# A change to a kernel

A Trainium2 kernel in Tile. Each change is traced through the code before it is run; then its result is given, and at the end why.

## The inputs

From the reference program:

~~~python
D_MODEL = 1024
BATCH = 1
SEQ = 512
DEPTH = 2
HALF = D_MODEL // 2
HGRN_HEADS = 4
HGRN_DIM = HALF // HGRN_HEADS
HGRN_CHUNK = 64
FOX_HEADS = 8
FOX_DIM = HALF // FOX_HEADS
LRU_WIDTH = HALF
LRU_BLOCKS = 8
LRU_BLOCK_DIM = LRU_WIDTH // LRU_BLOCKS
LRU_C = 8.0
CONV_WIDTH = 4
SB_HEADS = 8
SB_DIM = HALF // SB_HEADS
Q_BLOCK = 128
D_FF = -(-8 * D_MODEL // (3 * 256)) * 256
N_EVEN = (DEPTH + 1) // 2
N_ODD = DEPTH // 2
ALPHA = (2 * DEPTH) ** 0.25
BETA = (8 * DEPTH) ** -0.25
EVEN_IN = 7 * HALF + FOX_HEADS
ODD_IN = 2 * LRU_WIDTH + 3 * HALF
EPS = 1e-5
MLA_HEADS = 4
MLA_Q_LORA = 384
MLA_KV_LORA = 256
MLA_NOPE_DIM = 128
MLA_ROPE_DIM = 64
MLA_V_DIM = 128
MLA_WIDTH = MLA_HEADS * MLA_V_DIM
ROPE_THETA = 10000.0
MLSTM_HEADS = 4
MLSTM_HEAD_DIM = 64
MLSTM_WIDTH = MLSTM_HEADS * MLSTM_HEAD_DIM
MLSTM_CONV = 5
MLSTM_CHUNK = 64
FNET_GROUPS = 4
FNET_GROUP_DIM = 64
FNET_WIDTH = FNET_GROUPS * FNET_GROUP_DIM
MIX_WIDTH = MLA_WIDTH + MLSTM_WIDTH + FNET_WIDTH
def setup_inputs(seed=0):
    out = dict(first_inputs(seed))
    for name, value in second_inputs(seed + 1).items():
        if name != "x":
            out[name + "_2"] = value
    return out
def setup_inputs(seed=0):
    import zlib
    import numpy as np
    out = dict(_drawn_inputs(seed))
    spreads = {}
    factors = {'ev_fox_bf': 200.0,
     'hgrn_lb': 5.236,
     'ev_hgrn_norm_g': 8.0,
     'od_conv_b': 2.778,
     'od_gate_a_b': 8.0,
     'od_gate_x_b': 8.0,
     'ffn1_norm_2': 4.626,
     'mix_norm_2': 2.941,
     'mla_q_norm_2': 8.0,
     'mla_kv_norm_2': 8.0,
     'mlstm_conv_b_2': 3.094,
     'mlstm_i_bias_2': 8.0,
     'mlstm_head_norm_2': 22.623,
     'mlstm_skip_2': 8.0,
     'fnet_b_2': 14.085,
     'ffn2_norm_2': 6.132,
     'ple_gate_norm_2': 27.598,
     'ple_post_norm_2': 19.202,
     'final_norm_2': 21.867}
    for name, (base, spread) in spreads.items():
        noise = np.random.default_rng([zlib.crc32(name.encode()), seed]).standard_normal(out[name].shape)
        drawn = base * np.exp(spread * noise) if base else spread * noise
        out[name] = __import__('jax').numpy.asarray(drawn.astype(out[name].dtype))
    for name, factor in factors.items():
        out[name] = (out[name] * factor).astype(out[name].dtype)
    return out
~~~

## The kernel

This version passes the check below. Parts that the changes do not touch are left out, as marked.

~~~python
# ... lines 1 to 4 stand in the diff
from concourse import mybir
from concourse._compat import with_exitstack
F32 = mybir.dt.float32
F32R = mybir.dt.float32r
BF16 = mybir.dt.bfloat16
U8 = mybir.dt.uint8
I32 = mybir.dt.int32
AF = mybir.ActivationFunctionType
ALU = mybir.AluOpType
AX = mybir.AxisListType
S = 512
# ... lines 16 to 19 left out
ALPHA = 4.0 ** 0.25
EPS1 = 1e-5
EPS2 = 1e-6
MAGIC = 12582912.0
LEVELS = (64, 32, 16, 8, 4, 2, 1)
TMP = {"fa": 2, "ft": 2, "fh": 2, "sq": 2, "sqa": 1, "rsa": 1, "rsrow": 2}
def _t_units(w, kts):
# ... lines 27 to 29 left out
    for mt in range(m // 128):
        k0 = 0
        for n in kts:
            out.append(a[mt, :, k0:k0 + n, :].reshape(128, n * 128))
            k0 += n
    return out
def _v_units(w, per):
    k, n = w.shape
    a = w.reshape(k // 128, 128, n).transpose(1, 0, 2)
    return [a[:, i:i + per, :].reshape(128, per * n) for i in range(0, k // 128, per)]
def _cols(v):
    v = np.asarray(v)
    lead = int(np.prod(v.shape[:-1])) if v.ndim > 1 else 1
    return v.reshape(lead, v.shape[-1] // 128, 128).transpose(2, 0, 1).reshape(128, -1)
# ... lines 44 to 50 left out
def pack_weights(x):
    units = {}
    def put(name, lst):
        for i, u in enumerate(lst):
            units[(name, i)] = u
    w = x["ev_w_in"][0]
    sec = [w[:, i * 512:(i + 1) * 512] for i in range(7)]
    for n, i in (("qa", 0), ("fa", 1), ("ga", 3), ("qb", 4), ("kb", 5)):
        put(n, _t_units(sec[i], (8,)))
    put("ia", _v_units(sec[2], 2))
    put("vb", _v_units(sec[6], 2))
    fb = w[:, 3584:3592].reshape(8, 128, 8).transpose(1, 0, 2).reshape(128, 64)
    put("fb", [fb])
    put("ev_oa", _t_units(x["ev_w_out"][0][:512], (4,)))
# ... lines 65 to 131 left out
    return where, np.ascontiguousarray(np.concatenate(list(parts.values()), axis=1))
def pack_blocks(x):
    parts = {"ga": _pair_blocks(x["od_gate_a_w"][0]), "gx": _pair_blocks(x["od_gate_x_w"][0])}
# ... lines 135 to 142 left out
    return where, np.ascontiguousarray(np.concatenate(list(parts.values()), axis=1))
def make_consts():
# ... lines 145 to 147 left out
    c["ident"] = (p == f)
# ... lines 149 to 152 left out
    c["fox"] = np.where(f > p, NEG, 0.0)
    for m in LEVELS:
        blk = (p // (2 * m)) == (f // (2 * m))
        c[f"L{m}"] = blk & ((p // m) % 2 == 0) & ((f // m) % 2 == 1)
# ... lines 157 to 160 left out
    c["dup"] = (p >= 64) & (p - 64 == (f % 64))
# ... lines 162 to 173 left out
    arr = np.concatenate([np.asarray(a, np.float32) for a in c.values()], axis=1)
    s = np.arange(512)
    ang = 2.0 * np.pi * ((s[:, None] * s[None, :]) % 512) / 512.0
    sc = 1.0 / np.sqrt(512.0 * 64.0)
    dft = np.concatenate([np.cos(ang[:256, :257]) * sc, np.sin(ang[:256, 1:256]) * sc], axis=1)
    dft = dft.reshape(2, 128, 512).transpose(1, 0, 2).reshape(128, 1024)
    alt = np.tile(np.where(np.arange(257) % 2 == 0, sc, -sc), (128, 1))
    dft = np.concatenate([dft, alt], axis=1)
    return where, np.ascontiguousarray(arr), np.ascontiguousarray(dft.astype(np.float32))
class K:
    def __init__(self, ctx, tc, aps, wwhere, swhere, bwhere, cwhere, debug=None):
        self.ctx, self.tc, self.nc = ctx, tc, tc.nc
        self.aps, self.ww, self.sw, self.bw, self.cw = aps, wwhere, swhere, bwhere, cwhere
        self.debug = debug
        E = ctx.enter_context
        P = lambda name, bufs: E(tc.tile_pool(name=name, bufs=bufs))
        self.const = P("const", 1)
        self.res = P("res", 1)
        self.wraw = P("wraw", 4)
        self.whl = P("whl", 3)
        self.tmp = P("tmp", 1)
        self.mm = E(tc.tile_pool(name="mm", bufs=3, space=bass.MemoryType.PSUM))
        self.pss = E(tc.tile_pool(name="ps", bufs=2, space=bass.MemoryType.PSUM))
        self.pa = E(tc.tile_pool(name="pa", bufs=2, space=bass.MemoryType.PSUM))
        self.pc = E(tc.tile_pool(name="pc", bufs=1, space=bass.MemoryType.PSUM))
    def sc(self, name, i=0, n=1):
        o, _ = self.sw[name]
        return self.smalls[:, o + i:o + i + n]
    def cn(self, name):
        return self.cts[name]
    def load_consts(self, pool, names):
        o = self.cw[names[0]][0]
        n = sum(self.cw[k][1] for k in names)
        t = pool.tile([128, n], F32, name="c_" + names[0])
        self.nc.gpsimd.dma_start(t, self.aps["consts"][:, o:o + n])
        for k in names:
            a, m = self.cw[k]
            self.cts[k] = t[:, a - o:a - o + m]
        return t
    def as_bf16(self, pool, name):
        src = self.cn(name)
        t = pool.tile([128, src.shape[-1]], BF16, name="b_" + name)
        self.nc.vector.tensor_copy(t, src)
        return t
# ... lines 218 to 223 stand in the diff
        return self.tmp.tile([128, S], F32, tag=tag, name=tag, bufs=TMP[tag])
    def tap(self, name, ap):
        if self.debug is not None and name in self.debug:
            self.nc.sync.dma_start(self.debug[name], ap)
    def setup(self):
        nc, tc = self.nc, self.tc
        xT = self.aps["x"]
        self.h = [self.res.tile([128, S], F32, name=f"h{i}") for i in range(8)]
        self.xh = [self.res.tile([128, S], F32R, name=f"xh{i}") for i in range(8)]
        self.xl = [self.res.tile([128, S], F32R, name=f"xl{i}") for i in range(8)]
# ... lines 234 to 236 left out
        self.smalls = self.const.tile([128, n], F32, name="smalls")
        nc.scalar.dma_start(self.smalls, self.aps["smalls"])
        self.cts = {}
        self.load_consts(self.const, ["ident", "selneg", "inv", "sgn"])
# ... lines 241 to 248 stand in the diff
        nc.vector.memset(self.onesD, 1.0 / D)
        self.identb = self.const.tile([128, 128], BF16, name="identb")
        nc.vector.tensor_copy(self.identb, self.ident)
        self.selb = self.const.tile([128, 8], BF16, name="selb")
        nc.vector.tensor_copy(self.selb, self.cn("selneg"))
    def split(self, src, hi, lo, scale=None):
        nc = self.nc
        if scale is None:
            nc.scalar.copy(hi, src)
            nc.vector.tensor_tensor(lo, src, hi.bitcast(F32), op=ALU.subtract)
        else:
            nc.scalar.activation(hi, src, AF.Copy, scale=scale)
# ... lines 261 to 268 stand in the diff
                nc.scalar.copy(st[e][r], src[r])
            else:
                nc.scalar.activation(st[e][r], src[r], AF.Copy, scale=scale)
        for e in range(2):
            r = slice(64 * e, 64 * e + 64)
            if scale is None:
                nc.vector.tensor_tensor(lo[r], src[r], st[e][r].bitcast(F32), op=ALU.subtract)
            else:
                nc.vector.scalar_tensor_tensor(lo[r], src[r], scale, st[e][r].bitcast(F32), op0=ALU.mult, op1=ALU.subtract)
        for e in range(2):
            r, o = slice(64 * e, 64 * e + 64), slice(64 - 64 * e, 128 - 64 * e)
            nc.gpsimd.dma_start(st[e][o], (st[e] if dup else lo)[r])
        return st, lo
    def wunit(self, name, i):
        off, n = self.ww[(name, i)]
        raw = self.wraw.tile([128, 1024], F32, tag="raw", name="raw")
        self.nc.sync.dma_start(raw[:, :n], self.aps["w"][off:off + 128 * n].rearrange("(p n) -> p n", p=128))
        hi = self.whl.tile([128, 1024], F32R, tag="whi", name="whi")
        lo = self.whl.tile([128, 1024], F32R, tag="wlo", name="wlo")
# ... lines 288 to 294 stand in the diff
        i = k = 0
        for idx, nk in units:
            hi, lo = self.wunit(name, idx)
            for j in range(nk):
                wh, wl = hi[:, j * m:(j + 1) * m], lo[:, j * m:(j + 1) * m]
                for w, x in ((wh, rhs[k][0]), (wh, rhs[k][1]), (wl, rhs[k][0])):
# ... lines 301 to 308 stand in the diff
        for u in range(nunits):
            hi, lo = self.wunit(name, u)
            for tb in range(4):
                for j in range(per):
                    k = u * per + j
                    sl = slice(tb * 128, (tb + 1) * 128)
                    wh, wl = hi[:, j * width:(j + 1) * width], lo[:, j * width:(j + 1) * width]
# ... lines 316 to 322 stand in the diff
        nc.vector.tensor_tensor(tmp, y, y, op=ALU.mult)
        nc.vector.scalar_tensor_tensor(tmp, tmp, -0.5, v, op0=ALU.mult, op1=ALU.mult)
        nc.vector.scalar_tensor_tensor(dst, tmp, 1.5, y, op0=ALU.add, op1=ALU.mult)
    def rows_from_sq(self, parts, denom, eps):
        nc = self.nc
        ps = self.ps("c")
        ones = self.onesD if denom == D else self.ones
        for i, q in enumerate(parts):
            nc.tensor.matmul(ps, ones, q, start=(i == 0), stop=(i == len(parts) - 1))
        v = self.t("rsa")
        nc.vector.tensor_scalar(v, ps, 1.0 if denom == D else 1.0 / denom, eps, op0=ALU.mult, op1=ALU.add)
        r = self.t("rsrow")
        self.rsqrt(r, v, self.t("sq"), self.t("sqa"))
        return r
    def sumsq(self, tiles):
        nc = self.nc
        acc = self.t("sqa")
        for i, x in enumerate(tiles):
            if i == 0:
                nc.scalar.activation(acc, x, AF.Square)
                continue
            sq = self.t("sq")
            nc.scalar.activation(sq, x, AF.Square)
            if i < len(tiles) - 1:
                nc.gpsimd.tensor_tensor(acc, acc, sq, op=ALU.add)
        return [acc, sq]
    def ln_begin(self, alpha=ALPHA):
        self.ln_alpha = alpha
        self.ln_s = self.t("ft")
        self.ln_q = self.t("sqa")
        self.ln_c = self.t("ft")
        return self.ln_take
    def ln_take(self, m, ps):
        nc = self.nc
        h = self.h
        if m < 4:
# ... lines 359 to 365 left out
            nc.scalar.activation(self.ln_c, c, AF.Copy, scale=2.0)
# ... lines 367 to 377 left out
    def ln_square(self, m):
        nc = self.nc
        if m == 0:
            nc.scalar.activation(self.ln_q, self.h[m], AF.Square)
            return
        self.ln_last = self.t("sq")
        nc.scalar.activation(self.ln_last, self.h[m], AF.Square)
        if m < 7:
            nc.gpsimd.tensor_tensor(self.ln_q, self.ln_q, self.ln_last, op=ALU.add)
    def layer_norm(self, gi, scale=None):
# ... lines 388 to 392 left out
        sq = self.ps("c")
        nc.tensor.matmul(sq, self.onesD, self.ln_q, start=True, stop=False)
        nc.tensor.matmul(sq, self.onesD, self.ln_last, start=False, stop=True)
        m2 = self.t("sq")
        nc.scalar.activation(m2, mu, AF.Square)
        mus = self.t("ft")
        nc.scalar.copy(mus, mu)
        v = self.t("rsa")
        nc.vector.scalar_tensor_tensor(v, sq, EPS1, m2, op0=ALU.add, op1=ALU.subtract)
        r = self.t("rsrow")
        self.rsqrt(r, v, self.t("sq"), self.t("ft"))
        for i in range(8):
            (nc.gpsimd if i < 4 else nc.vector).tensor_tensor(h[i], h[i], mus, op=ALU.subtract)
        for i in range(8):
            y = self.t("fa")
            nc.vector.tensor_tensor(y, h[i], r, op=ALU.mult)
            g, b = self.sc("lng", gi * 8 + i), self.sc("lnb", gi * 8 + i)
            if scale is None:
                nc.scalar.activation(self.xh[i], y, AF.Identity, scale=g, bias=b)
                nc.scalar.activation(h[i], y, AF.Identity, scale=g, bias=b)
                nc.vector.tensor_tensor(self.xl[i], h[i], self.xh[i].bitcast(F32), op=ALU.subtract)
            else:
                nc.scalar.activation(h[i], y, AF.Identity, scale=g, bias=b)
    def rms_start(self, name, layer):
        for i in range(8):
            self.split(self.h[i], self.xh[i], self.xl[i], scale=self.sc(name, layer * 8 + i))
        return self.rows_from_sq(self.sumsq(self.h), D, EPS2)
    @property
    def xs(self):
        return list(zip(self.xh, self.xl))
    def ffn(self, names, rs, finish):
        nc, tc = self.nc, self.tc
        g, u, d = names
        with tc.tile_pool(name="ffn", bufs=1) as fp:
# ... lines 427 to 435 stand in the diff
                a = self.t("fa")
                if rs is not None:
                    t1 = self.t("ft")
                    nc.vector.tensor_tensor(t1, pg, rs, op=ALU.mult)
                    nc.scalar.activation(a, t1, AF.Silu)
# ... lines 441 to 443 left out
                else:
                    nc.scalar.activation(a, pg, AF.Silu)
                hp = self.t("fh")
                nc.vector.tensor_tensor(hp, a, pu, op=ALU.mult)
                self.split(hp, hh[f], hl[f])
            if finish is None:
                finish = self.ln_begin()
            for m in range(8):
                ps = self.gemm(d, ((3 * m, 8), (3 * m + 1, 8), (3 * m + 2, 6)), list(zip(hh, hl)))
                finish(m, ps)
    def res_add(self, m, ps):
        self.nc.vector.tensor_tensor(self.h[m], self.h[m], ps, op=ALU.add)
    def res_half(self, m, ps):
        t = self.t("fh")
        self.nc.scalar.activation(t, ps, AF.Copy, scale=0.5)
        self.nc.vector.tensor_tensor(self.h[m], self.h[m], t, op=ALU.add)
    def lower_bounds(self, p, w):
        nc = self.nc
        lb3 = self.sc("lb", 0, 12).rearrange("p (r t) -> p r t", r=3)
# ... lines 463 to 479 left out
    def mixer_even(self):
        nc, tc = self.nc, self.tc
        with ExitStack() as st:
            p = st.enter_context(tc.tile_pool(name="even", bufs=1))
            w = st.enter_context(tc.tile_pool(name="evenw", bufs=2))
            yh, yl = self.xh, self.xl
            lmask = p.tile([128, len(LEVELS), 128], U8, name="lmask")
            with tc.tile_pool(name="evc", bufs=1) as cp:
                self.load_consts(cp, ["fox"] + [f"L{m}" for m in LEVELS])
                foxb = self.as_bf16(p, "fox")
                for i, m in enumerate(LEVELS):
                    nc.vector.tensor_copy(lmask[:, i, :], self.cn(f"L{m}"))
            reset = p.tile([128, S], F32, name="reset")
            nc.vector.memset(reset, 1.0)
            nc.vector.memset(reset.rearrange("p (c t) -> p c t", t=128)[:, :, 0:1], 0.0)
            lb, lbc = self.lower_bounds(p, w)
            kT = p.tile([128, 4, 512], F32, tag="kT", name="kT")
            lf = p.tile([128, 4, 512], F32, tag="lf", name="lf")
            for hd in range(4):
                ps = self.gemm("fa", ((hd, 8),), self.xs)
                k, l = kT[:, hd, :], lf[:, hd, :]
                nc.scalar.activation(l, ps, AF.Sigmoid)
                nc.scalar.activation(k, ps, AF.Sigmoid, scale=-1.0)
                nc.vector.tensor_scalar(k, k, lbc[:, hd:hd + 1], None, op0=ALU.mult)
                nc.vector.tensor_scalar(l, l, lbc[:, hd:hd + 1], lb[:, hd:hd + 1], op0=ALU.mult, op1=ALU.add)
            for hd in range(4):
                nc.scalar.activation(lf[:, hd, :], lf[:, hd, :], AF.Ln)
            qT = []
            for hd in range(4):
                ps = self.gemm("qa", ((hd, 8),), self.xs)
# ... lines 510 to 568 stand in the diff
            for m in range(8):
                take(m, self.gemm("ev_ob", ((m, 4),), self.xs[4:]))
    def qk(self, sp, qs, ql, ks, r0, b):
        nc = self.nc
        n = max(256, (b + 1) * 128)
        sl = slice(b * 128, (b + 1) * 128)
        nc.tensor.matmul(sp[:, :n], qs[:, sl], ks[:, :n], start=True, stop=False)
        nc.tensor.matmul(sp[:, :n], ql[r0:r0 + 64, sl], ks[r0:r0 + 64, :n], start=False, stop=False)
    def softmax_rows(self, w, sp, n, scale):
        nc = self.nc
        mx = w.tile([128, 1], F32, name="smx", bufs=4)
# ... lines 580 to 598 stand in the diff
        idm = self.ident.rearrange("p (o s) -> p o s", o=1).to_broadcast([128, 4, 128])
        nc.vector.tensor_tensor(ST.rearrange("p (c t) -> p c t", c=4), sp.rearrange("p (c t) -> p c t", c=4), idm, op=ALU.mult)
        for i, m in enumerate(LEVELS):
            nb = S // (2 * m)
            v4 = lambda x: x.rearrange("p (n e m) -> p n e m", e=2, m=m)
            v3 = lambda x: x.rearrange("p (n m) -> p n m", m=2 * m)
            dl = self.t("fh")
            nc.vector.tensor_tensor(v3(dl), v3(b), v3(b)[:, :, m - 1:m].to_broadcast([128, nb, 2 * m]), op=ALU.subtract)
            nc.scalar.activation(v4(dl)[:, :, 0, :], v4(dl)[:, :, 0, :], AF.Exp, scale=-1.0)
            nc.scalar.activation(v4(dl)[:, :, 1, :], v4(dl)[:, :, 1, :], AF.Exp)
# ... lines 609 to 621 stand in the diff
        b3 = b.rearrange("p (c t) -> p c t", t=128)
        kd = self.t("fh")
# ... lines 624 to 648 stand in the diff
        l = self.t("fa")[:rows]
        nc.scalar.activation(l, z, AF.Abs)
# ... lines 651 to 657 stand in the diff
        b = self.t("ft")[:8]
# ... lines 659 to 672 stand in the diff
        nc.gpsimd.memset(t, 0.0)
        o, n = self.bw[name]
        src = self.aps["blocks"]
        for e in range(2):
            nc.sync.dma_start(t[64 * e:64 * e + 64, :, 64 * e:64 * e + 64], src[64 * e:64 * e + 64, o:o + n].rearrange("p (t j) -> p t j", j=64))
        return t
    def mixer_odd(self):
        nc, tc = self.nc, self.tc
        with ExitStack() as st:
            p = st.enter_context(tc.tile_pool(name="odd", bufs=1))
            w = st.enter_context(tc.tile_pool(name="oddw", bufs=2))
            yh, yl = self.xh, self.xl
            self.load_consts(p, ["sb"])
            sbb = self.as_bf16(p, "sb")
            bda = self.block_diag(p, "ga", 4)
            bdx = self.block_diag(p, "gx", 4)
            lam = self.sc("lam", 0, 4)
            e = w.tile([128, 4], F32, name="l_e")
            nc.scalar.activation(e, lam, AF.Abs)
            nc.scalar.activation(e, e, AF.Exp, scale=-1.0)
# ... lines 693 to 705 left out
            sp = w.tile([128, 4], F32, name="l_sp")
            nc.vector.tensor_scalar(sp, lam, -1.0, 0.0, op0=ALU.mult, op1=ALU.max)
            nc.vector.tensor_tensor(sp, sp, s, op=ALU.add)
            c8p = p.tile([128, 4], F32, name="c8p")
            nc.vector.tensor_scalar(c8p, sp, 8.0, None, op0=ALU.mult)
            c8n = p.tile([128, 4], F32, name="c8n")
            nc.vector.tensor_scalar(c8n, sp, -8.0, None, op0=ALU.mult)
# ... lines 713 to 715 left out
            for t in range(4):
                ps = self.gemm("xr", ((t, 8),), self.xs)
                x = self.t("ft")
                nc.scalar.copy(x, ps)
                c = xc4[:, t, :]
                nc.vector.tensor_scalar(c, x, self.sc("ocw", 3 * 4 + t), self.sc("ocb", t), op0=ALU.mult, op1=ALU.add)
                for j in range(3):
                    d = 3 - j
                    nc.vector.scalar_tensor_tensor(c[:, d:], x[:, :S - d], self.sc("ocw", j * 4 + t), c[:, d:], op0=ALU.mult, op1=ALU.add)
                xc.append(c)
            for t in range(4):
                for bd, bias, lst in ((bda, "gab", r_), (bdx, "gxb", i_)):
                    ps = self.ps("s")
                    nc.tensor.matmul(ps, bd[:, t, :], xc[t], start=True, stop=True)
                    o = i4[:, t, :] if lst is i_ else p.tile([128, S], F32, name=f"lg_{bias}{t}")
                    nc.scalar.activation(o, ps, AF.Sigmoid, bias=self.sc(bias, t))
                    lst.append(o)
            a_, u_ = [], []
            for t in range(4):
                a = p.tile([128, S], F32, name=f"la{t}")
                nc.scalar.activation(a, r_[t], AF.Exp, scale=c8n[:, t:t + 1])
                th = r_[t]
                nc.scalar.activation(th, r_[t], AF.Tanh, scale=c8p[:, t:t + 1])
                a_.append(a)
                u_.append(th)
            for t in range(4):
                dn = self.t("fh")
# ... lines 743 to 754 left out
            for pr in range(4):
                qs, ql = self.stack(w, self.gemm("qd", ((pr, 8),), self.xs), "aq", True, scale=0.125)
                ks, _ = self.stack(w, self.gemm("kd", ((pr, 8),), self.xs), "ak", False)
                o = self.ps("c")
                for e in range(2):
                    hd = 2 * pr + e
                    r0 = 64 * e
                    pt = p.tile([128, 4, 512], F32, tag=("xc4", "i4")[e], name="spt")
                    for b in range(4):
                        n = (b + 1) * 128
                        sp = self.ps("s")
# ... lines 766 to 775 left out
                        tp = self.ps("a")
# ... lines 777 to 781 left out
                yd.append(p.tile([128, S], F32, name=f"yd{pr}"))
# ... lines 783 to 843 left out
    def rope(self, dst, x, swapped):
        nc = self.nc
        t = self.t("fa")
        nc.vector.tensor_tensor(t, swapped, self.sinT, op=ALU.mult)
        nc.vector.tensor_tensor(dst, x, self.cosT, op=ALU.mult)
# ... lines 849 to 857 left out
    def mixer2(self, i):
        nc, tc = self.nc, self.tc
        with ExitStack() as st:
# ... lines 861 to 876 left out
            tp = self.ps("a")
# ... lines 878 to 890 left out
            with tc.tile_pool(name="mla", bufs=1, side="right") as mp:
                with tc.tile_pool(name="mlstm", bufs=1) as sp:
                    gcol, rows = self.mlstm_gates(sp, i, krx)
                    kT = self.mlstm_maps(sp, i, mx, xc)
                    kv = self.mla_maps(p, mp, i, krx, cq, ckv)
                    self.mlstm_heads(sp, i, mx, kT, mvf, xc, mfb, gcol, rows, mo)
                with tc.tile_pool(name="fnet", bufs=1) as fp:
                    self.mla(mp, i, *kv)
                    self.fnet(fp, i, fin)
            ya = [(xh[k], xl[k]) for k in (5, 6, 7, 4)]
# ... lines 901 to 904 left out
    def mlstm_gates(self, pool, i, krx):
# ... lines 906 to 909 left out
        with self.tc.tile_pool(name="gates", bufs=1) as p:
            lf = p.tile([8, S], F32, name="glf")
# ... lines 912 to 914 left out
            for d in range(2):
# ... lines 916 to 927 left out
                for b in (0, 1, 2, 3) if d == 0 else (3, 2, 1, 0):
                    sl = slice(b * 128, (b + 1) * 128)
# ... lines 930 to 938 left out
                for s in range(4):
                    run = None
                    for tb in range(s, 4) if d == 0 else range(s, -1, -1):
                        sl = slice(tb * 128, (tb + 1) * 128)
# ... lines 943 to 952 left out
            tp = self.ps("a")
# ... lines 954 to 959 left out
    def mlstm_maps(self, p, i, mx, xc):
# ... lines 961 to 963 left out
        kT = []
# ... lines 965 to 977 left out
    def mlstm_heads(self, p, i, qT, kT, mv, xc, mfb, gcols, rows, mo):
# ... lines 979 to 983 left out
        with self.tc.tile_pool(name="mheads", bufs=1) as w:
            for h in range(4):
                r0 = 64 * (h % 2)
                A = [[None] * 4, [None] * 4]
                for s in range(4):
                    sp = self.ps("s")
                    nc.tensor.matmul(sp, kT[h // 2][r0:r0 + 64, s * 128:(s + 1) * 128], qT[h // 2][r0:r0 + 64, :], start=True, stop=True)
                    for d in range(2):
                        lo, hi = (s * 128, S) if d == 0 else (0, (s + 1) * 128)
# ... lines 993 to 1004 left out
                for d in range(2):
                    o = self.ps("c")
                    for tb in range(4):
                        ss = list(range(0, tb + 1)) if d == 0 else list(range(tb, 4))
                        for j, s in enumerate(ss):
                            a, lo = A[d][s]
# ... lines 1011 to 1025 left out
    def mlstm_finish(self, w, i, t, hm, xc, mo):
        nc = self.nc
        hp = hm[:, :, 2 * t:2 * t + 2, :]
        sq = self.t("fa").rearrange("p (t h c) -> p t h c", t=4, h=2)
# ... lines 1030 to 1036 left out
        tp = self.ps("a")
        for tb in range(4):
            nc.tensor.transpose(tp[:, tb * 128:(tb + 1) * 128], hn[:, tb, :, :].rearrange("p h c -> p (h c)"), self.ident)
        x = self.t("fa")
        nc.scalar.activation(x, tp, AF.Copy, scale=self.sc("mlstm_head_norm", i * 2 + t))
# ... lines 1042 to 1045 left out
    def mla_maps(self, cp, p, i, krx, cq, ckv):
# ... lines 1047 to 1057 left out
        nc.tensor.matmul(kd, self.cn("dup")[64:128, :], krx[64:128, :], start=True, stop=True)
        ks = self.acc()
# ... lines 1060 to 1083 left out
        ps = self.gemm_v(f"ukv{i}", 1, 2, 512, xk)
        for tb in range(4):
            nc.scalar.copy(v[:, tb, :], ps[tb])
        return qn, qr, kn, kr, v
    def mla(self, p, i, qn, qr, kn, kr, v):
        nc, tc = self.nc, self.tc
        scale = 192.0 ** -0.5
        with tc.tile_pool(name="mlaw", bufs=2, side="right") as w:
            for h in range(4):
                r0 = 64 * (h % 2)
                pt = w.tile([128, 4, 512], F32, name="mpt", bufs=1)
                for b in range(4):
                    sl = slice(b * 128, (b + 1) * 128)
                    sp = self.ps("s")
                    nc.tensor.matmul(sp, qn[h][:, sl], kn[h], start=True, stop=False)
                    nc.tensor.matmul(sp, qr[h // 2][r0:r0 + 64, sl], kr[r0:r0 + 64, :], start=False, stop=True)
                    pn = self.softmax_rows(w, sp, S, scale)
                    tp = self.ps("a")
# ... lines 1102 to 1111 left out
    def fnet(self, p, i, fin):
# ... lines 1113 to 1117 left out
        tab, alt = dft[:, :1024].rearrange("p (b s) -> p b s", b=2), dft[:, 1024:]
        for t in range(2):
# ... lines 1120 to 1122 left out
            for a in range(2):
                f = self.t("fh")[:, :256]
                nc.vector.tensor_tensor(f[:, 1:256], z[:, 1:256], z[:, 257:512][:, ::-1], op=(ALU.add, ALU.subtract)[a])
                if a == 0:
                    nc.scalar.copy(f[:, 0:1], z[:, 0:1])
# ... lines 1128 to 1131 left out
            abs_ = p.tile([128, 4, 128], F32, name="f_ab", bufs=2)
            nc.scalar.copy(abs_, ab.rearrange("p (k c) -> p k c", c=128))
            m = p.tile([128, 1], F32, name="f_m", bufs=2)
            nc.vector.tensor_copy(m, mid[:, 0:1])
            eo = self.acc()
            for o, n, k in ((0, 257, 0), (257, 255, 2)):
                for b in range(2):
                    nc.tensor.matmul(eo[:, o:o + n], abs_[:, k + b, :], tab[:, b, o:o + n], start=(b == 0), stop=(b == 1))
            e = self.t("fa")[:, :257]
            nc.vector.scalar_tensor_tensor(e, alt, m, eo[:, :257], op0=ALU.mult, op1=ALU.add)
            y = self.t("ft")
            nc.scalar.copy(y[:, 0:257:256], e[:, 0:257:256])
            nc.vector.tensor_tensor(y[:, 1:256], e[:, 1:256], eo[:, 257:], op=ALU.subtract)
            nc.vector.tensor_tensor(y[:, 257:][:, ::-1], e[:, 1:256], eo[:, 257:], op=ALU.add)
            ps = self.acc()
            nc.tensor.matmul(ps, bdw[:, t, :], y, start=True, stop=True)
            z = self.t("fa")
            nc.vector.tensor_scalar(z, ps, self.sc("fnet_b", i * 2 + t), None, op0=ALU.add)
            self.tap(f"yf{i}{t}", z)
            k = (7, 4)[t]
            self.split(z, self.xh[k], self.xl[k])
    def ple(self, i):
        nc, tc = self.nc, self.tc
        with tc.tile_pool(name="ple", bufs=1) as p:
            ph, pl = [], []
            for k in range(2):
# ... lines 1158 to 1161 left out
                self.split(x, a, b)
                ph.append(a)
                pl.append(b)
            e = []
            for m in range(8):
                ps = self.gemm(f"plep{i}", ((m, 2),), list(zip(ph, pl)))
                t = p.tile([128, S], F32, name=f"e{m}")
                nc.scalar.copy(t, ps)
                e.append(t)
            re = self.rows_from_sq(self.sumsq(e), D, EPS2)
            for m in range(8):
                nc.vector.scalar_tensor_tensor(e[m], e[m], self.sc("ple_post_norm", i * 8 + m), re, op0=ALU.mult, op1=ALU.mult)
            rs = self.rms_start("ple_gate_norm", i)
            for m in range(8):
                ps = self.gemm(f"pleg{i}", ((m, 8),), self.xs)
# ... lines 1177 to 1181 left out
    def final(self, out):
        nc = self.nc
        r = self.rows_from_sq(self.sumsq(self.h), D, EPS2)
        for i in range(8):
            y = self.t("fa")
            nc.vector.scalar_tensor_tensor(y, self.h[i], self.sc("fin_norm", i), r, op0=ALU.mult, op1=ALU.mult)
            nc.sync.dma_start(out[i * 128:(i + 1) * 128, :], y)
    def taph(self, name):
        if self.debug is not None and name in self.debug:
            for i in range(8):
                self.nc.sync.dma_start(self.debug[name][i * 128:(i + 1) * 128, :], self.h[i])
    def run(self, out, stages=99):
        self.setup()
# ... lines 1195 to 1200 stand in the diff
            self.layer_norm(2 * l + 1, None if l == 0 else "rms")
            self.taph(f"ln{l}b")
        for i in range(2):
            rs = self.rms_start("ffn1_norm", i)
# ... lines 1205 to 1214 left out
def _turns(e):
    from fractions import Fraction
# ... lines 1217 to 1220 left out
def prepare(inputs):
    x = {k: np.asarray(v) for k, v in inputs.items()}
    ww, units, total = pack_weights(x)
    flat = np.empty(total, np.float32)
    for k, u in units.items():
# ... lines 1226 to 1242 left out
def kernel_body(ctx, tc, aps, wheres, out, debug=None):
    k = K(ctx, tc, aps, *wheres, debug=debug)
    k.run(out)
def kernel(**inputs):
    import concourse.bacc as _bacc
    from concourse.bass_utils import run_bass_kernel_spmd as _run
# ... lines 1249 to 1259 left out
~~~

## The check

Each version is built for the chip and then run in the instruction-level simulator with its race detector on. The run must end, and the outputs must be finite and agree with the reference within bounds. A version can fail by a data race, a semaphore race, a deadlock, NaN or inf, wrong values, a read of memory that it has not written, or a refusal by the build. The simulator fills memory that was never written with NaN and refuses most reads of bytes that still belong to an earlier tile. Tile gives a tile its slot at its first write; tiles of one tag take their slots in the order in which the code first writes them, while other ready work may be reordered; a deadlock over slots is found when the kernel is built.

## Change 1, to the kernel above

~~~diff
--- before.py
+++ after.py
@@ -1,4 +1,5 @@
 from contextlib import ExitStack
+from itertools import chain
 import numpy as np
 import concourse.bass as bass
 import concourse.tile as tile
@@ -218,6 +219,8 @@
     def acc(self):
         return self.mm.tile([128, S], F32, tag="mm", name="mm")
     def ps(self, which):
+        if which == "m":
+            return self.acc()
         pool = {"s": self.pss, "a": self.pa, "c": self.pc}[which]
         return pool.tile([128, S], F32, tag="p" + which, name="p" + which)
     def t(self, tag):
@@ -241,8 +244,6 @@
         for i in range(8):
             self.split(self.h[i], self.xh[i], self.xl[i])
         self.ident = self.cn("ident")
-        self.cosT = self.res.tile([128, S], F32, name="cosT")
-        self.sinT = self.res.tile([128, S], F32, name="sinT")
         self.ones = self.const.tile([128, 128], F32, name="ones")
         nc.vector.memset(self.ones, 1.0)
         self.onesD = self.const.tile([128, 128], F32, name="onesD")
@@ -261,8 +262,8 @@
             nc.vector.scalar_tensor_tensor(lo, src, scale, hi.bitcast(F32), op0=ALU.mult, op1=ALU.subtract)
     def stack(self, w, src, tag, dup, scale=None):
         nc = self.nc
-        st = [w.tile([128, S], F32R, name=f"{tag}{e}") for e in range(2)]
-        lo = w.tile([128, S], F32R, name=f"{tag}l") if dup else self.t("fh").bitcast(F32R)
+        st = [w.tile([128, S], F32R, name=f"{tag}{e}", bufs=2) for e in range(2)]
+        lo = w.tile([128, S], F32R, name=f"{tag}l", bufs=2) if dup else self.t("fh").bitcast(F32R)
         for e in range(2):
             r = slice(64 * e, 64 * e + 64)
             if scale is None:
@@ -288,7 +289,7 @@
         self.nc.scalar.copy(hi[:, :n], raw[:, :n])
         self.nc.vector.tensor_tensor(lo[:, :n], raw[:, :n], hi[:, :n].bitcast(F32), op=ALU.subtract)
         return hi, lo
-    def gemm(self, name, units, rhs, m=128, ps=None):
+    def gemm_steps(self, name, units, rhs, m=128, ps=None):
         nc = self.nc
         ps = self.acc() if ps is None else ps
         n = 3 * len(rhs)
@@ -301,8 +302,10 @@
                     nc.tensor.matmul(ps[:m, :], w, x, start=(i == 0), stop=(i == n - 1))
                     i += 1
                 k += 1
+                if k < len(rhs):
+                    yield
         return ps
-    def gemm_v(self, name, nunits, per, width, lhs):
+    def gemm_v_steps(self, name, nunits, per, width, lhs):
         nc = self.nc
         ps = [self.acc() for _ in range(3)] + [self.ps("c")]
         nk = len(lhs)
@@ -316,7 +319,22 @@
                     xh, xl = lhs[k][0][:, sl], lhs[k][1][:, sl]
                     for i, (a, b) in enumerate(((xh, wh), (xh, wl), (xl, wh))):
                         nc.tensor.matmul(ps[tb][:, :width], a, b, start=(k == 0 and i == 0), stop=(k == nk - 1 and i == 2))
+                    yield
         return ps
+    @staticmethod
+    def finish(steps):
+        while True:
+            try:
+                next(steps)
+            except StopIteration as e:
+                return e.value
+    def gemm(self, *a, **k):
+        return self.finish(self.gemm_steps(*a, **k))
+    def gemm_v(self, *a, **k):
+        return self.finish(self.gemm_v_steps(*a, **k))
+    def stack_steps(self, w, name, i, tag, dup, scale=None):
+        ps = yield from self.gemm_steps(name, ((i, 8),), self.xs)
+        return self.stack(w, ps, tag, dup, scale)
     def rsqrt(self, dst, v, y, tmp):
         nc = self.nc
         nc.scalar.activation(y, v, AF.Abs_reciprocal_sqrt)
@@ -427,9 +445,9 @@
             hh = [fp.tile([128, S], F32R, name=f"hh{i}") for i in range(NF)]
             hl = [fp.tile([128, S], F32R, name=f"hl{i}") for i in range(NF)]
             for f in range(NF):
-                if g == "a_g0" and f == 2:
+                if g == "a_g1" and f == 2:
                     self.rope_tables()
-                if g == "a_g1" and f == 8:
+                if g == "a_g1" and f == 16:
                     self.rope_sines()
                 pg = self.gemm(g, ((f, 8),), self.xs)
                 pu = self.gemm(u, ((f, 8),), self.xs, ps=self.ps("s"))
@@ -510,59 +528,55 @@
                 q = p.tile([128, S], F32, name=f"qT{hd}")
                 nc.scalar.copy(q, ps)
                 qT.append(q)
-            va = p.tile([128, 4, 512], F32, name="va")
-            ps = self.gemm_v("ia", 4, 2, 512, self.xs)
-            for tb in range(4):
-                nc.scalar.copy(va[:, tb, :], ps[tb])
-            for hd in range(4):
-                self.hgrn_head(p, w, hd, qT[hd], kT[:, hd, :], lf[:, hd, :], va, reset, lmask)
-            psf = self.gemm("fb", ((0, 8),), self.xs, m=8)
-            c3 = self.fox_decay(p, psf)
-            vb = p.tile([128, 4, 512], F32, name="vb")
-            ps = self.gemm_v("vb", 4, 2, 512, self.xs)
-            for tb in range(4):
-                nc.scalar.copy(vb[:, tb, :], ps[tb])
-            yb = []
-            for pr in range(4):
-                qs, ql = self.stack(w, self.gemm("qb", ((pr, 8),), self.xs), "aq", True, scale=0.125)
-                ks, _ = self.stack(w, self.gemm("kb", ((pr, 8),), self.xs), "ak", False)
-                o = self.ps("c")
-                for e in range(2):
-                    hd = 2 * pr + e
-                    r0 = 64 * e
-                    pt = p.tile([128, 4, 512], F32, tag=("kT", "lf")[e], name="fpt")
-                    for b in range(4):
-                        n = (b + 1) * 128
-                        sp = self.ps("s")
-                        self.qk(sp, qs[e], ql, ks[e], r0, b)
-                        nc.tensor.matmul(sp[:, :n], self.selb[0:96, hd:hd + 1].to_broadcast([96, 128]), c3[0:96, :n], start=False, stop=False)
-                        nc.tensor.matmul(sp[:, b * 128:n], self.identb, foxb, start=False, stop=True)
-                        pn = self.softmax_rows(w, sp, n, 1.0)
-                        tp = self.ps("a")
-                        for kk in range(b + 1):
-                            nc.tensor.transpose(tp[:, kk * 128:(kk + 1) * 128], pn[:, kk * 128:(kk + 1) * 128], self.ident)
-                        nc.scalar.copy(pt[:, 0:b + 1, b * 128:n], tp[:, :n].rearrange("p (k q) -> p k q", q=128))
-                    for kk in range(4):
-                        nc.tensor.matmul(o[r0:r0 + 64, kk * 128:], vb[:, kk, hd * 64:(hd + 1) * 64], pt[:, kk, kk * 128:], start=(kk == 0), stop=(kk == 3))
-                yb.append(p.tile([128, S], F32, name=f"yb{pr}"))
-                nc.vector.tensor_copy(yb[pr], o)
-                self.tap(f"yb{pr}", yb[pr])
-            for hd in range(4):
-                ps = self.gemm("ga", ((hd, 8),), self.xs)
-                g = self.t("fa")
-                nc.scalar.activation(g, ps, AF.Silu)
-                o = qT[hd]
-                sq = self.t("sq")
-                nc.scalar.activation(sq, o, AF.Square)
-                r = self.rows_from_sq([sq], 128, EPS1)
-                nc.vector.scalar_tensor_tensor(o, o, self.sc("hng"), r, op0=ALU.mult, op1=ALU.mult)
-                nc.vector.tensor_tensor(o, o, g, op=ALU.mult)
-                self.tap(f"ya{hd}", o)
-            for hd in range(4):
-                self.split(qT[hd], yh[hd], yl[hd])
-            for m in range(8):
-                ps = self.gemm("ev_oa", ((m, 4),), self.xs[:4])
-                nc.vector.scalar_tensor_tensor(self.h[m], self.h[m], ALPHA, ps, op0=ALU.mult, op1=ALU.add)
+            with tc.manual_schedule(engines={mybir.EngineType.PE}):
+                va = p.tile([128, 4, 512], F32, name="va")
+                vb = p.tile([128, 4, 512], F32, name="vb")
+                c3 = p.tile([128, S], BF16, name="c3")
+                yb = [p.tile([128, S], F32, name=f"yb{pr}") for pr in range(4)]
+                prep = {}
+                def values(name, v):
+                    ps = yield from self.gemm_v_steps(name, 4, 2, 512, self.xs)
+                    for tb in range(4):
+                        nc.scalar.copy(v[:, tb, :], ps[tb])
+                def decay():
+                    psf = yield from self.gemm_steps("fb", ((0, 8),), self.xs, m=8)
+                    self.fox_decay(c3, psf)
+                def pair(pr):
+                    q = yield from self.stack_steps(w, "qb", pr, "aq", True, scale=0.125)
+                    k = yield from self.stack_steps(w, "kb", pr, "ak", False)
+                    prep[pr] = q, k
+                def heads(hds, banks):
+                    for hd in hds:
+                        yield from self.hgrn_head(w, hd, qT[hd], kT[:, hd, :], lf[:, hd, :], va, reset, lmask, banks)
+                def gate(hd):
+                    ps = yield from self.gemm_steps("ga", ((hd, 8),), self.xs)
+                    g = self.t("fa")
+                    nc.scalar.activation(g, ps, AF.Silu)
+                    o = qT[hd]
+                    sq = self.t("sq")
+                    nc.scalar.activation(sq, o, AF.Square)
+                    r = self.rows_from_sq([sq], 128, EPS1)
+                    nc.vector.scalar_tensor_tensor(o, o, self.sc("hng"), r, op0=ALU.mult, op1=ALU.mult)
+                    nc.vector.tensor_tensor(o, o, g, op=ALU.mult)
+                    self.tap(f"ya{hd}", o)
+                def first_out():
+                    for hd in range(4):
+                        self.split(qT[hd], yh[hd], yl[hd])
+                    for m in range(8):
+                        ps = yield from self.gemm_steps("ev_oa", ((m, 4),), self.xs[:4])
+                        nc.vector.scalar_tensor_tensor(self.h[m], self.h[m], ALPHA, ps, op0=ALU.mult, op1=ALU.add)
+                        yield
+                hs = heads((0, 1), ("s", "a"))
+                for n, _ in enumerate(chain(values("ia", va), decay(), values("vb", vb), pair(0))):
+                    if n % 4 == 3:
+                        next(hs, None)
+                for _ in hs:
+                    pass
+                hs = heads((2, 3), ("m", "c"))
+                fill = chain(pair(1), gate(0), pair(2), gate(1), pair(3), gate(2), gate(3), first_out())
+                self.pipeline(self.fox_steps(w, prep, vb, c3, foxb, yb), 32, 2, hs, fill, 3)
+                for _ in fill:
+                    pass
             for pr in range(4):
                 self.split(yb[pr], yh[4 + pr], yl[4 + pr])
             take = self.ln_begin(1.0)
@@ -580,19 +594,19 @@
         nc.vector.tensor_reduce(mx, sp[:, :n], axis=AX.X, op=ALU.max)
         nm = w.tile([128, 1], F32, name="snm", bufs=4)
         nc.vector.tensor_scalar(nm, mx, -scale, None, op0=ALU.mult)
-        e = w.tile([128, S], F32, name="sme")
+        e = w.tile([128, S], F32, name="sme", bufs=3)
         sm = w.tile([128, 1], F32, name="ssm", bufs=4)
         nc.scalar.activation(e[:, :n], sp[:, :n], AF.Exp, bias=nm, scale=scale, accum_out=sm)
         rc = w.tile([128, 1], F32, name="src", bufs=4)
         nc.vector.reciprocal(rc, sm)
         nc.gpsimd.tensor_scalar(e[:, :n], e[:, :n], rc, None, op0=ALU.mult)
         return e
-    def hgrn_head(self, p, w, hd, q, k, lf, va, reset, lmask):
+    def hgrn_head(self, w, hd, q, k, lf, va, reset, lmask, banks):
         nc = self.nc
         b = lf
         nc.vector.tensor_tensor_scan(b, reset, lf, 0.0, op0=ALU.mult, op1=ALU.add)
-        ST = w.tile([128, S], F32, name="hg_st", bufs=1)
-        sp = self.ps("s")
+        ST = self.t("rsa")
+        sp = self.ps(banks[0])
         for c in range(4):
             sl = slice(c * 128, (c + 1) * 128)
             nc.tensor.matmul(sp[:, sl], k[:, sl], q[:, sl], start=True, stop=True)
@@ -609,13 +623,15 @@
             x = self.t("ft")
             nc.gpsimd.tensor_tensor(v4(x)[:, :, 0, :], v4(dl)[:, :, 0, :], v4(k)[:, :, 0, :], op=ALU.mult)
             nc.vector.tensor_tensor(v4(x)[:, :, 1, :], v4(dl)[:, :, 1, :], v4(q)[:, :, 1, :], op=ALU.mult)
-            sp = self.ps("s")
+            yield
+            sp = self.ps(banks[0])
             for c in range(4):
                 sl = slice(c * 128, (c + 1) * 128)
                 nc.tensor.matmul(sp[:, sl], x[:, sl], x[:, sl], start=True, stop=True)
             mk = lmask[:, i:i + 1, :].to_broadcast([128, 4, 128])
             nc.vector.copy_predicated(ST.rearrange("p (c t) -> p c t", c=4), mk, sp.rearrange("p (c t) -> p c t", c=4))
-        eb = w.tile([128, S], F32, name="hg_eb", bufs=1)
+        yield
+        eb = self.t("sqa")
         nc.scalar.activation(eb, b, AF.Exp)
         qd = self.t("ft")
         nc.vector.tensor_tensor(qd, q, eb, op=ALU.mult)
@@ -624,25 +640,28 @@
         nc.vector.tensor_tensor(kd.rearrange("p (c t) -> p c t", t=128), b3, b3[:, :, 127:128].to_broadcast([128, 4, 128]), op=ALU.subtract)
         nc.scalar.activation(kd, kd, AF.Exp, scale=-1.0)
         nc.gpsimd.tensor_tensor(kd, kd, k, op=ALU.mult)
-        tp = self.ps("a")
+        tp = self.ps(banks[1])
         for c in range(3):
             nc.tensor.transpose(tp[:, c * 128:(c + 1) * 128], kd[:, c * 128:(c + 1) * 128], self.ident)
         kt = w.tile([128, 384], F32, name="hg_kt", bufs=1)
         nc.scalar.copy(kt, tp[:, :384])
-        up = self.ps("a")
+        yield
+        up = self.ps(banks[1])
         for c in range(3):
             nc.tensor.matmul(up[:, c * 128:(c + 1) * 128], kt[:, c * 128:(c + 1) * 128], va[:, c, hd * 128:(hd + 1) * 128], start=True, stop=True)
         st = w.tile([128, 3, 128], F32, name="hg_S", bufs=1)
         nc.vector.tensor_copy(st[:, 0, :], up[:, 0:128])
         for c in (1, 2):
             nc.vector.scalar_tensor_tensor(st[:, c, :], st[:, c - 1, :], eb[:, c * 128 + 127:c * 128 + 128], up[:, c * 128:(c + 1) * 128], op0=ALU.mult, op1=ALU.add)
-        o = self.ps("c")
+        yield
+        o = self.ps(banks[1])
         for c in range(4):
             sl = slice(c * 128, (c + 1) * 128)
             nc.tensor.matmul(o[:, sl], va[:, c, hd * 128:(hd + 1) * 128], ST[:, sl], start=True, stop=(c == 0))
             if c:
                 nc.tensor.matmul(o[:, sl], st[:, c - 1, :], qd[:, sl], start=False, stop=True)
         nc.vector.tensor_copy(q, o)
+        yield
     def log_sigmoid_rows(self, z, x, bias, rows):
         nc = self.nc
         nc.vector.tensor_scalar(z, x, bias, None, op0=ALU.add)
@@ -651,7 +670,7 @@
         nc.scalar.activation(l, l, AF.Exp, scale=-1.0)
         nc.scalar.activation(l, l, AF.Ln, bias=1.0)
         nc.vector.scalar_tensor_tensor(z, z, 0.0, l, op0=ALU.min, op1=ALU.subtract)
-    def fox_decay(self, p, psf):
+    def fox_decay(self, c3, psf):
         nc = self.nc
         z = self.t("fh")[:8]
         self.log_sigmoid_rows(z, psf[:8, :], self.sc("bf")[:8], 8)
@@ -659,14 +678,64 @@
         nc.vector.memset(b, 1.0)
         c = self.t("fa")[:8]
         nc.vector.tensor_tensor_scan(c, b, z, 0.0, op0=ALU.mult, op1=ALU.add)
-        c3 = p.tile([128, S], BF16, name="c3")
         nc.vector.memset(c3, 0.0)
         for i in range(3):
             nc.vector.tensor_copy(c3[32 * i:32 * i + 8, :], c)
             if i < 2:
                 nc.vector.tensor_copy(b, c3[32 * i:32 * i + 8, :])
                 nc.vector.tensor_tensor(c, c, b, op=ALU.subtract)
-        return c3
+    @staticmethod
+    def pipeline(steps, n, lead, side, fill, per):
+        first, second, third = steps
+        for j in range(n + lead + 1):
+            if j < n:
+                first(j, fill)
+            next(side, None)
+            for _ in range(per):
+                next(fill, None)
+            if 0 <= j - lead < n:
+                second(j - lead)
+            if 0 <= j - lead - 1 < n:
+                third(j - lead - 1)
+    def fox_steps(self, w, prep, vb, c3, foxb, yb):
+        nc = self.nc
+        live = {}
+        def first(j, fill):
+            pr, e, b = j // 8, j // 4 % 2, j % 4
+            while pr not in prep:
+                next(fill)
+            (qs, ql), (ks, _) = prep[pr]
+            n = (b + 1) * 128
+            sp = self.ps("s")
+            self.qk(sp, qs[e], ql, ks[e], 64 * e, b)
+            hd = 2 * pr + e
+            nc.tensor.matmul(sp[:, :n], self.selb[0:96, hd:hd + 1].to_broadcast([96, 128]), c3[0:96, :n], start=False, stop=False)
+            nc.tensor.matmul(sp[:, b * 128:n], self.identb, foxb, start=False, stop=True)
+            live[j] = self.softmax_rows(w, sp, n, 1.0)
+        def second(j):
+            b = j % 4
+            live[j] = self.transposed(w, live[j], b + 1)
+        def third(j):
+            pr, e, b = j // 8, j // 4 % 2, j % 4
+            self.weighted(yb[pr], vb, 2 * pr + e, e, b, live.pop(j))
+            if j % 8 == 7:
+                self.tap(f"yb{pr}", yb[pr])
+        return first, second, third
+    def transposed(self, w, x, n):
+        nc = self.nc
+        tp = self.ps("a")
+        for k in range(n):
+            nc.tensor.transpose(tp[:, k * 128:(k + 1) * 128], x[:, k * 128:(k + 1) * 128], self.ident)
+        pt = w.tile([128, S], F32, name="apt", bufs=2)
+        nc.scalar.copy(pt[:, :n * 128], tp[:, :n * 128])
+        return pt
+    def weighted(self, y, v, hd, e, b, pt):
+        nc = self.nc
+        o = self.ps("a")
+        r, sl = slice(64 * e, 64 * e + 64), slice(b * 128, (b + 1) * 128)
+        for k in range(b + 1):
+            nc.tensor.matmul(o[r, 0:128], v[:, k, hd * 64:(hd + 1) * 64], pt[:, k * 128:(k + 1) * 128], start=(k == 0), stop=(k == b))
+        nc.vector.tensor_copy(y[r, sl], o[r, 0:128])
     def block_diag(self, pool, name, nt):
         nc = self.nc
         t = pool.tile([128, nt, 128], F32, name=f"bd_{name}")
@@ -1195,6 +1264,10 @@
         for l in range(2):
             (self.mixer_even, self.mixer_odd)[l]()
             self.taph(f"mix{l}")
+            if l == 1:
+                tab = self.ctx.enter_context(self.tc.tile_pool(name="rope", bufs=1))
+                self.cosT = tab.tile([128, S], F32, name="cosT")
+                self.sinT = tab.tile([128, S], F32, name="sinT")
             self.layer_norm(2 * l)
             self.taph(f"ln{l}a")
             self.ffn((f"a_g{l}", f"a_u{l}", f"a_d{l}"), None, None)
~~~

### Trace

1. Hunks in order.
 - Import of `chain`.
 - `ps("m")` routes to `acc()`: tag `mm`, 3 banks.
 - `cosT`/`sinT` leave `res`.
 - `stack` states `bufs=2`.
 - `gemm` and `gemm_v` become generators with `yield`, drained by `finish`; `stack_steps` is added.
 - `ffn`: `rope_tables` at `a_g1`, f 2; `rope_sines` at f 16.
 - `mixer_even`: heads, gemms and attention interleaved under `manual_schedule` for PE; `va`, `vb`, `c3`, `yb` allocated first.
 - `softmax_rows`: `sme` gets 3 buffers.
 - `hgrn_head`: a generator; `ST` moves to tag `rsa`, `eb` to tag `sqa`; PSUM tags come from `banks`.
 - `fox_decay` takes `c3`.
 - `pipeline`, `fox_steps`, `transposed`, `weighted` are new: tags `ps`, `pa`, `apt`.
 - `run`: a pool `rope` at l = 1.

2. Generators. `gemm_steps` yields after each k except the last, so 8 rhs pairs give 7 yields, and the caller's tail runs on the next pull. `gemm_v_steps` yields 4 units * 4 tb * 2 = 32 times. `finish` is also a parameter name in `ffn`, but that one is a local; `self.finish` is reached only in `gemm` and `gemm_v`. The drained forms issue the same matmuls as before. Closed.

3. First phase. Is `va` read before it is written? The chain yields n = 0..31 for `ia`, 32..38 for `fb`, 39..70 for `vb`, 71..84 for pair 0. `hs` advances at n = 3, 7, ... Head 0's advances: 1 runs the scan, the diagonal and the preparation of level 64; 2..7 run levels 64..2 and prepare the next; 8 runs level 1 and stops at the yield after the loop; 9 does `eb`, `qd`, `kd`, transposes, `kt`; 10 does `up` and `st`; 11 does `o` and the copy to `q`. Advance 8 is at n = 31, 9 at n = 35, 10 at n = 39. The copies into `va` run on the pull that yields n = 32. So `up`, which reads `va`, comes after them. Closed.

4. First phase slots. `ia` holds three `mm` banks and `pc`; heads 0 and 1 use `("s", "a")`, so no PSUM tag is shared. `decay` runs its tail on the pull that yields n = 39: `ft` for `b`, while head 0's `qd` holds one of two `ft` slots; the other is free. `fa` and `fh` have two slots as well; `kd` in `fh` is finished with at advance 9. No call of `rows_from_sq` falls here, so `rsa` and `sqa` belong to the heads alone. The 85 yields give 21 advances; the remainder is drained by `for _ in hs`. Closed.

5. Second phase, trip j = 0. `prep[0]` is filled by then, since the chain ran to its end. `first(0)` writes `ps("s")`, then `next(side)` starts head 2: `ST = self.t("rsa")`, diagonal into `ps("m")`, `ST` written by the `tensor_tensor` with `idm`. Then three pulls of `fill`. `TMP` gives `"rsa": 1`, `"sqa": 1`, and `pc` has `bufs=1`.

6. Does anything else take `rsa` while head 2's `ST` lives? `gate` calls `self.rows_from_sq([sq], 128, EPS1)`, which does `ps = self.ps("c")`, one matmul, then `v = self.t("rsa")` and `tensor_scalar(v, ps, ...)`. When does gate 0's tail fall? Pulls 1..14 are pair 1 (7 yields for q, 7 for k). Pull 15 ends pair 1 and gives gate 0's first yield; pulls 15..21 are gate 0's seven yields; pull 22 runs its tail. Three pulls a trip: trip 0 has 1..3, trip 6 has 19..21, trip 7 has 22..24. `first` pulls nothing more before j = 8. So the tail runs in trip 7, after `next(side)` number 8.

7. Head 2 after 8 advances stands at the yield following the levels. `ST` is still to be read by `nc.tensor.matmul(o[:, sl], va[...], ST[:, sl], ...)` in advance 11, trip 10. Head 2's `tp = self.ps(banks[1])` is advance 9, trip 8, with `banks[1] == "c"`.

8. The waits, with code order per tag:
 - tag `rsa`: head 2's `ST`, then gate 0's `v`. `v` cannot be first written until `ST` is released, which needs head 2's `o` matmuls to be done.
 - tag `pc`: gate 0's `ps` (trip 7), then head 2's `tp` (trip 8), `up` (trip 9), `o` (trip 10). `ps` is released only after the `tensor_scalar` that writes `v` has read it.
 - `o` needs `st`, which needs `up`, which needs `kt`, which needs `tp`; and `o` itself needs the one `pc` bank after them.

 So `v` waits on `ST`, `ST` on `o`, `o` on the `pc` bank, and that bank on the instruction writing `v`.

9. Can reordering break the ring? VectorE is not under the manual schedule, so its later head work could be brought forward, but `o` is a PE matmul. PE is scheduled by hand in code order, with gate 0's `ones` matmul ahead of head 2's transposes. Even with PE free, tiles of tag `pc` are first written in code order. Could `pc` or `rsa` have another slot? `self.pc = P("pc", 1)`-style bufs is 1 and `t` passes `bufs=TMP[tag]`, 1 for `rsa`; the diff alters neither. The ring stays, on every schedule.

10. Would an earlier event take `rsa` or end head 2 sooner? Only `next(side, None)` advances it, once a trip, and the fill is pulled otherwise only in `first` when `pr not in prep`, first possible at j = 8, where `prep[1]` is already set by pull 15. The ring is met.

11. Remaining places. `eb` in `sqa`, allocated in trip 8, comes after gate 0's use of `sqa` in `rsqrt`, so it too queues behind the blocked gate: a second edge of the same kind. `weighted` writes `o[r, 0:128]` and copies just that part; `transposed` reads only columns softmax wrote, `n * 128`. `c3` is zeroed whole before its 96 rows are read. `cosT` and `sinT` are allocated before the ffn of l = 1; `rope_tables` and `rope_sines` both run inside that ffn. SBUF growth is small: `apt` 4 KiB and one more `sme` of 2 KiB a partition against `hg_st`, `hg_eb`, `cosT`, `sinT` given back. The Trainium skill does not say anything on the slot order; it is the code's tags that decide.

12. Weighing. The only fault found is the ring between the single `rsa` slot and the single `pc` bank, first closed by gate 0 in trip 7 against head 2. It does not depend on timing. The forecast is that the build finds a deadlock over slots, before any value is computed.

Verdict before the run: it deadlocks (chance of passing: 4 in 100).

### Result

The version deadlocked.

~~~text
DeadlockException: Deadlock detected!
Tile rsa_1497 (needed by I-1498, InstTensorScalarPtr from kernel.py::351) is waiting for a slot of tag 'rsa' (without tag= or offset=, a tile's tag is its name) of pool 'tmp' (bufs=1); all of that tag's slots are held by rsa_1133.
Tile whi_1899 (needed by I-1901, InstTensorCopy from kernel.py::289) is waiting for a slot of tag 'whi' (without tag= or offset=, a tile's tag is its name) of pool 'whl' (bufs=3); all of that tag's slots are held by whi_1511, whi_1621, whi_1737.
Tile raw_2382 (needed by I-2383, InstDMACopy from kernel.py::286) is waiting for a slot of tag 'raw' (without tag= or offset=, a tile's tag is its name) of pool 'wraw' (bufs=4); all of that tag's slots are held by raw_1897, raw_2011, raw_2122, raw_2274.
Tile pc_1555 (needed by I-1556, InstMatmult from kernel.py::645) is waiting for a slot of tag 'pc' (without tag= or offset=, a tile's tag is its name) of pool 'pc' (bufs=1); all of that tag's slots are held by pc_1495.
If the tiles on a line above must be live at the same time, raise bufs= for their tag or give some of them another tag.
  line 1329, in kernel: with tile.TileContext(nc, schedule_with_timeline_sim=True) as tc:
~~~

## Trying a fix

Steps 6 to 8 found it. `rsa_1497` is gate 0's `v`, written by I-1498 at line 351; `rsa_1133` is head 2's `ST`. `pc_1495` is the gate's `ps`, and `pc_1555` at line 645 is head 2's `tp`. `ST` needs a slot that no gate queues for alone.

~~~diff
--- before.py
+++ after.py
@@ -606,5 +606,5 @@
         b = lf
         nc.vector.tensor_tensor_scan(b, reset, lf, 0.0, op0=ALU.mult, op1=ALU.add)
-        ST = self.t("rsa")
+        ST = self.t("rsrow")
         sp = self.ps(banks[0])
         for c in range(4):
~~~

`rsrow` has two slots: `ST` holds one and each gate's short-lived `r` the other. Gate 0's `v` then proceeds and frees `pc` and `sqa` before trip 8. Gate 1 falls in trip 14, between `eb` of heads 2 and 3; gate 2 in trip 21 follows head 3's `o`. No bytes are added. Left as risks are SBUF totals with the third `sme` in the later mixers, and faults in left-out lines that the deadlock hid. Chance of passing: 80 in 100.

The patched version passed the check.

The run confirms that the ring is gone and that no second fault stood behind it for the check; the patched version was not run on a chip. The patch cures the fault for the check. It keeps the interleaving and adds no tile memory, but `ST` now shares the two `rsrow` slots with the gates' `r`.

## Why change 1 failed

A tag's slot is reusable only after its holder's last reader, and tiles of one tag are first written in code order; the message shows the wait, and `TMP` and `bufs=1` give the counts. Before the change `ST` had its own tag `hg_st`, and all gates followed all heads, so no gate could queue behind a live `ST`.

On a chip. The build stops while the instructions are being ordered, so no program exists and nothing reaches a chip.

The trace in hindsight. Steps 6 to 8 decided it: pull 22 in trip 7, head 2 at 8 advances, and the ring of `rsa` and `pc`. Step 9 misquotes the pool: "`self.pc = P("pc", 1)`-style" stands for `self.pc = E(tc.tile_pool(name="pc", bufs=1, space=bass.MemoryType.PSUM))`; its count of 1 is right.

The second edge of step 11, `eb` in `sqa` behind the blocked gate, hung on the same wait of `v` for `ST`: the patched version takes that wait away, leaves `eb` there and passes. Gates 0 to 3 fall in trips 7, 14, 21 and 23. In code order `eb` is written in trips 8 and 19 and last read, by the writes of `st`, in trips 9 and 20.

To carry over. When two blocks are interleaved and share tags, find each point where one block asks for a tag whose slots are all held by live tiles of the other. Then check whether the asking block meanwhile holds a slot that the other must get before it can release those tiles. With more than one slot, count the tiles that are live together.
